# A change to a kernel

A Trainium2 kernel in Tile. Each change is traced through the code before it is run; then its result is given, and at the end why.

## The inputs

From the reference program:

~~~python
D_MODEL = 1024
BATCH = 1
SEQ = 128
DEPTH = 1
DEC_BATCH = 1
DEC_SEQ = 1024
PAST_LEN = 128
GRID_W = 64
MLA_HEADS = 8
Q_RANK = 384
KV_RANK = 256
NOPE_DIM = 64
ROPE_DIM = 32
MLA_V_DIM = 64
ROPE_BASE = 10000.0
Q_BLOCK = 128
MLA_SCALE = (NOPE_DIM + ROPE_DIM) ** -0.5
MLSTM_HEADS = 4
MLSTM_DK = 128
MLSTM_DV = 256
MLSTM_CHUNK = 64
FFN_HIDDEN = ((8 * D_MODEL // 3 + 255) // 256) * 256
EPS = 1e-6
IN_SIZES = (Q_RANK, KV_RANK, ROPE_DIM,
            MLSTM_HEADS * MLSTM_DK, MLSTM_HEADS * MLSTM_DK, MLSTM_HEADS * MLSTM_DV,
            4 * MLSTM_HEADS, MLSTM_HEADS * MLSTM_DV, 2 * D_MODEL)
N_IN = Q_RANK + KV_RANK + ROPE_DIM + 2 * MLSTM_HEADS * MLSTM_DK + 2 * MLSTM_HEADS * MLSTM_DV + 4 * MLSTM_HEADS + 2 * D_MODEL
kernel_name = "hybrid_mla_mlstm_diffusion_step"
~~~

The reference program's inputs, by name, type and shape:

~~~text
x_prompt: float32 [1, 128, 1024]
x_sample: float32 [1, 1024, 1024]
cache_ckv: float32 [1, 1, 128, 256]
cache_krope: float32 [1, 1, 128, 32]
state_C: float32 [1, 1, 2, 4, 256, 128]
state_n: float32 [1, 1, 2, 4, 128]
state_m: float32 [1, 1, 2, 4]
c: float32 [1, 1024]
c_ctx: float32 [1024]
w_mod: float32 [1, 1024, 6144]
b_mod: float32 [1, 6144]
g_norm_mix: float32 [1, 1024]
w_in: float32 [1, 1024, 5808]
b_gates: float32 [1, 16]
g_q_norm: float32 [1, 384]
w_uq: float32 [1, 384, 768]
g_kv_norm: float32 [1, 256]
w_ukv: float32 [1, 256, 1024]
g_mlstm_norm: float32 [1, 1024]
w_o_mla: float32 [1, 512, 1024]
w_o_mlstm: float32 [1, 1024, 1024]
w_out: float32 [1, 1024, 1024]
g_norm_ffn: float32 [1, 1024]
w_ffn_in: float32 [1, 1024, 5632]
w_ffn_out: float32 [1, 2816, 1024]
g_final: float32 [1024]
~~~

## The kernel

This version passes the check below. Parts that the changes do not touch are left out, as marked.

~~~python
import contextlib
import itertools
import numpy as np
import concourse.bass as bass
import concourse.tile as tile
from concourse import mybir
from concourse.masks import make_identity
F32 = mybir.dt.float32
R32 = mybir.dt.float32r
I32 = mybir.dt.int32
AF = mybir.ActivationFunctionType
ALU = mybir.AluOpType
# ... lines 13 to 15 left out
P = 128
D = 1024
KD = 8
TP = 128
TS = 1024
T = TP + TS
NCH = T // P
CW = 384
CHUNKS = [(i * CW, CW) for i in range(T // CW)]
HM = 4
DK = 128
DV = 256
VW = DV + 1
# ... lines 29 to 32 left out
ROPE = 32
AV = 64
QK = NOPE + ROPE
FFN = 2816
NF = FFN // P
HK = NF // 2
# ... lines 39 to 43 left out
GT = T // 2
HT = GT // 2
# ... lines 46 to 48 left out
class K:
# ... lines 50 to 53 left out
    def nm(self, s):
        self.n += 1
        return f"{s}_{self.n}"
    def hi(self, out, in_, scale=None):
        if scale is None:
            i = self.nc.scalar.activation(out, in_, AF.Copy)
        else:
            i = self.nc.scalar.activation(out, in_, AF.Copy, scale=scale)
        return i.ins
    def lo(self, out, in_, hi):
        return self.nc.vector.tensor_sub(out, in_, f32v(hi)).ins
    PB = {("ps1", "mm"): 6, ("ps1", "mx"): 2,
          ("ps2", "mm"): 2, ("ps2", "p1"): 4, ("ps2", "p3"): 2, ("ps3", "mx"): 3, ("ps3", "st"): 2, ("ps3", "pv"): 2, ("ps3", "mm"): 1, ("ps4", "mm"): 6, ("ps4", "m6"): 2}
    def bank(self, pool, tag):
        return pool.tile([P, 512], F32, name=self.nm(tag), tag=tag, bufs=self.PB[(pool.name, tag)])
    def load_w(self, src, kt, w, bufs=None):
        nc = self.nc
        n = kt * w
        raw = self.wp.tile([P, n], F32, name=self.nm("wr"), tag="wr", bufs=self.wb[0])
        nc.sync.dma_start(raw, src)
        h = self.wp.tile([P, n], R32, name=self.nm("wh"), tag="wo", bufs=self.wb[1])
        l = self.wp.tile([P, n], R32, name=self.nm("wl"), tag="wo", bufs=self.wb[1])
        self.hi(h, raw)
        self.lo(l, raw, h)
        return (h.rearrange("p (k f) -> p k f", k=kt), l.rearrange("p (k f) -> p k f", k=kt))
    def mm3(self, out, lhs, rhs, first, last):
        mm = self.nc.tensor.matmul
        mm(out, lhs[0], rhs[0], start=first, stop=False)
        mm(out, lhs[0], rhs[1], start=False, stop=False)
        self.pe = mm(out, lhs[1], rhs[0], start=False, stop=last).ins
    def gemm_tile(self, w, x, evac, pool, tag, chunks=CHUNKS, m=P, f0=0):
        kt = len(x)
        for ci, (c0, cw) in enumerate(chunks):
            ps = self.bank(pool, tag)
            for k in range(kt):
                self.mm3(ps[:m, :cw], (w[0][:, k, f0:f0 + m], w[1][:, k, f0:f0 + m]),
                         (x[k][0][:, c0:c0 + cw], x[k][1][:, c0:c0 + cw]), k == 0, k == kt - 1)
            evac(ps, c0, cw)
# ... lines 92 to 98 left out
        for _ in range(3):
# ... lines 100 to 103 left out
    def row_rstd(self, rbc, acc, n, pool, pp, tag, chunks=CHUNKS):
        nc = self.nc
        for c0, cw in chunks:
            nt = -(-cw // P)
            at = [min(i * P, cw - P) for i in range(nt)]
            st = self.bank(pp, tag)
            for i in range(nt):
                nc.tensor.matmul(st[:, i:i + 1], acc[:, c0 + at[i]:c0 + at[i] + P], self.ones[:, 0:1],
                                 start=True, stop=True)
            r = self.rsqrt(st[:, :nt], nt, n, pool)
            dg = pool.tile([P, nt, P], F32, name=self.nm("dg"), tag="rs_d")
            for i in range(nt):
                nc.vector.tensor_scalar(dg[:, i, :], self.ident, r[:, i:i + 1], None, op0=ALU.mult)
            bc = self.bank(pp, tag)
            for i in range(nt):
                s = slice(i * P - at[i], P)
                nc.tensor.matmul(bc[:, i * P:i * P + P - s.start], self.ones, dg[:, i, s], start=True, stop=True)
            nc.scalar.copy(rbc[:, c0:c0 + cw], bc[:, :cw])
    def sq_acc(self, acc, x, first, pool, w=T, tag="sq", bufs=None):
        nc = self.nc
        if first:
            nc.scalar.activation(acc, x, AF.Square)
        else:
            s = pool.tile([P, w], F32, name=self.nm("sq"), tag=tag, bufs=bufs)
            nc.scalar.activation(s, x, AF.Square)
            nc.vector.tensor_add(acc, acc, s)
    def modulate(self, raw, t, sc, sh, k):
        nc = self.nc
        nc.vector.tensor_scalar(raw[:, :TP], t[:, :TP], sc[:, k, 0:1], sh[:, k, 0:1], op0=ALU.mult, op1=ALU.add)
        nc.vector.tensor_scalar(raw[:, TP:], t[:, TP:], sc[:, k, 1:2], sh[:, k, 1:2], op0=ALU.mult, op1=ALU.add)
    def build(self):
        tc, nc, a, o = self.tc, self.nc, self.a, self.o
        with tc.tile_pool(name="const", bufs=1) as cp, \
# ... lines 137 to 144 left out
            self.mod2 = cp.tile([P, 4, 8, 2], F32, name="mod2")
            self.A1 = cp.tile([P, 8, 2], F32, name="A1")
            self.A2 = cp.tile([P, 8, 2], F32, name="A2")
# ... lines 148 to 156 left out
    def pool(self, name, **kw):
        return self.tc.tile_pool(name=name, bufs=1, reuse_waits="tile", **kw)
    def dram(self):
# ... lines 160 to 166 left out
        self.d_z = t([24, P, T], F32, name="d_z")
        self.d_hm = t([KD, P, T], F32, name="d_hm")
        self.d_qn = t([HA * NOPE, T], F32, name="d_qn")
        self.d_qr = t([HA * ROPE, T], F32, name="d_qr")
        self.d_ko = t([HA * NOPE, NK], F32, name="d_ko")
        self.d_vo = t([HA, P, NCH + 1, AV], F32, name="d_vo")
        self.d_kpe = t([ROPE, T], F32, name="d_kpe")
        self.d_att = [t([P, 2, T], F32, name=f"d_att{k}") for k in range(4)]
# ... lines 175 to 180 stand in the diff
        raws = []
        def load(i):
            src, kt, w = specs[i]
            raw = self.wp.tile([P, kt * w], F32, name=self.nm("wr"), tag="wr", bufs=self.wb[0])
            self.nc.sync.dma_start(raw, src)
            raws.append(raw)
        for i in range(min(ahead, len(specs))):
            load(i)
        if prime:
            yield
        for i, (_, kt, w) in enumerate(specs):
            if i + ahead < len(specs):
                load(i + ahead)
            h, l = (self.wp.tile([P, kt * w], R32, name=self.nm(n), tag="wo", bufs=self.wb[1]) for n in ("wh", "wl"))
            self.last = self.hi(h, raws[i]), self.lo(l, raws[i], h)
            yield (h.rearrange("p (k f) -> p k f", k=kt), l.rearrange("p (k f) -> p k f", k=kt))
    def push(self, gen):
        self.q.append(gen)
    def tick(self, n=1):
        while n and self.q:
            try:
                next(self.q[0])
                n -= 1
            except StopIteration:
                self.q.pop(0)
    def store(self, *args):
        self.stores.append(args)
    def flush(self, keep=0):
        while len(self.stores) > keep:
# ... lines 210 to 212 left out
    def rows(self, rbc, acc, n, pool, pp, tag):
        nc = self.nc
        W = acc.shape[-1]
# ... lines 216 to 235 left out
        return self.arB.tile(list(shape), dt, name=self.nm(name), tag=f"b{i}")
    def M(self, i, shape, name, dt=F32):
        return self.mp.tile(list(shape), dt, name=self.nm(name), tag=f"m{i}")
    def inputs(self):
        es = contextlib.ExitStack
        rb, ps, mm = es(), es(), es()
# ... lines 242 to 247 left out
        self.wp = self.w2.enter_context(self.pool("w"))
        self.wb = (4, 4)
        self.ub = 5
        pp = self.pp = ps.enter_context(self.tc.tile_pool(name="ps1", bufs=1, space=PSUM, reuse_waits="tile"))
# ... lines 252 to 255 left out
        self.sp = mm.enter_context(self.pool("u"))
# ... lines 257 to 276 left out
    def start(self, vp):
        nc, a, pp = self.nc, self.a, self.pp
        es = contextlib.ExitStack()
        sp = es.enter_context(self.pool("s1"))
# ... lines 281 to 283 left out
        XS = ((4, 2), (3, 12))
        X = [[self.slot(XS[i][j], [P, 4, GT], f"x{i}{j}", F32) for j in range(2)] for i in range(2)]
        xv = lambda k, j: X[k // 4][j][:, k % 4]
        def xload(j):
            for k in range(0, KD, 2):
                nc.sync.dma_start(X[k // 4][j][:, k % 4:k % 4 + 2],
                                  a["xT"][k:k + 2, :, j * GT:(j + 1) * GT].rearrange("k p t -> p k t"))
# ... lines 291 to 314 left out
            rw[f] = self.wp.tile([P, D], F32, name=self.nm("wr"), tag="wr", bufs=self.wb[0])
# ... lines 316 to 333 left out
        ar = self.slot(13, [P, 2, T], "ar", F32)
        acc, rbc = ar[:, 0], ar[:, 1]
        wv, vraw = {}, {}
        def vload(i):
            vraw[i] = self.wp.tile([P, 4 * DV], F32, name=self.nm("wr"), tag="wr", bufs=self.wb[0])
# ... lines 339 to 345 left out
            w = [self.wp.tile([P, 4 * DV], R32, name=self.nm(n), tag="wo", bufs=self.wb[1]) for n in ("wh", "wl")]
# ... lines 347 to 384 left out
        ps = {}
# ... lines 386 to 397 left out
        GA, GB = (0, 1, 2, 3, 5, 6), (7, 8, 4)
# ... lines 399 to 439 left out
                if k < KD - 1:
                    rload(f + 2 + i)
                row(f + i)
            rparams(k)
            for j, g in ((0, G0), (1, G1)):
                modk(k, j)
                vk(g, k)
        copy4(1)
# ... lines 448 to 453 stand in the diff
                    if h == 0 and grp is GA:
                        continue
                    for c in grp:
                        vmm(h, c, k)
                    if grp is GB and k in (3, 7) and h + 1 < HM:
                        loadv(h + 1, k // 4)
# ... lines 460 to 467 stand in the diff
        G = self.nc.gpsimd
        (b11, b12), (b21, b22) = X
        sub = lambda o, x, y: G.tensor_tensor(o, x, y, op=ALU.subtract)
        def split(name, src, i, j):
            h, l = self.slot(i, [P, 4, GT], "th"), self.slot(j, [P, 4, GT], "tl")
            self.hop[name] = (h, l)
            self.hi(h, src)
            yield
            self.lo(l, src, h)
            yield
        t1 = self.slot(7, [P, 4, GT], "t1", F32)
        sub(t1, b12, b11)
        yield
        yield
        yield from split("T1", t1, 4, 5)
        sub(b12, b22, b12)
        yield
        sub(b22, b22, t1)
        yield
        yield
        yield from split("T3", b12, 6, 7)
        t4 = xp.tile([P, 4, GT], F32, name="t4")
        sub(t4, b21, b22)
        yield
        yield
        yield from split("T2", b22, 2, 3)
        yield from split("T4", t4, 12, 13)
    def z_lat(self, x):
# ... lines 496 to 498 left out
        def lat_pair(names, ws, sq, acc):
            def dst(g):
                for nm, s in names:
                    if nm not in R:
                        R[nm] = self.M(s, [P, T], nm)
                return [R[nm][:, col(j, g)] for nm, _ in names for j in range(2)]
            def done(g):
# ... lines 506 to 513 left out
        acc = self.M(2, [P, T], "lacc")
# ... lines 515 to 518 left out
        acc = self.M(2, [P, T], "lacc")
# ... lines 520 to 531 left out
    def z_qk(self, h, x):
        nc, a, pp = self.nc, self.a, self.pp
        t = []
        def dst(g):
            if not t:
                t.extend(self.M(s, [P, T], n) for s, n in zip((0, 1) if h % 2 else (3, 5), ("qr", "kr")))
            return [t[i][:, j * GT + g * HT:j * GT + (g + 1) * HT] for i in range(2) for j in range(2)]
# ... lines 539 to 558 left out
    def z_big(self, p, x):
        nc = self.nc
        z = {}
        def dst(g):
            z[g] = self.M((0, 1)[g] if p % 2 else (3, 5)[g], [P, 2, 2, HT], "zo")
            return [z[g][:, i, j] for i in range(2) for j in range(2)]
        def done(g):
# ... lines 566 to 573 left out
    def background(self):
        nc, a = self.nc, self.a
        W = 512
        ms = self.bp.tile([P, 2, 32, 2], F32, name="ms")
        ws, old = {}, []
        def load(i):
            ws[i] = self.M(4 if i % 2 else 2, [P, 2, W], "wm")
            e, n = i // 16, 2 * (i % 16)
            nc.sync.dma_start(ws[i], a["wm2"][n:n + 2, :, e * W:(e + 1) * W].rearrange("n p k -> p n k"))
        def acc():
# ... lines 584 to 615 left out
        ka, kb, c0, c1 = (t[:, i] for i in range(4))
# ... lines 617 to 621 left out
        nc.gpsimd.tensor_tensor(ka, ka, c0, op=ALU.mult)
# ... lines 623 to 628 left out
    def gates(self):
        nc, a, o, pp = self.nc, self.a, self.o, self.pp
        V, S = nc.vector, nc.scalar
        M = self.M(4, [P, T], "g")
# ... lines 633 to 637 left out
        I, F, A, U, L, Z, N, E = (g() for _ in range(8))
        sel, sm, GB, SB = g(17), g(1, 8), g(2), g(18)
# ... lines 640 to 653 left out
        V.tensor_scalar(F, F, bf, None, op0=ALU.add)
        S.activation(A, F, AF.Abs)
        S.activation(A, A, AF.Exp, scale=-1.0)
        V.tensor_scalar(U, A, 1.0, None, op0=ALU.add)
# ... lines 658 to 663 left out
        V.scalar_tensor_tensor(F, F, 0.0, L, op0=ALU.min, op1=ALU.subtract)
        for r, st, _ in dirs:
            V.tensor_tensor_scan(A[r][:, ::st], self.ones[r], F[r][:, ::st], 0.0, op0=ALU.mult, op1=ALU.add)
        yield
        V.scalar_tensor_tensor(I, I, bi, A, op0=ALU.add, op1=ALU.subtract)
        for r, st, _ in dirs:
            V.tensor_tensor_scan(F[r][:, ::st], Z[r], I[r][:, ::st], NEG, op0=ALU.add, op1=ALU.max)
        nc.gpsimd.memset(GB, 0.0)
        for r, _, e in dirs:
# ... lines 673 to 678 left out
        ps = self.bank(pp, "mx")
        nc.tensor.matmul(ps[0:8, 0:18], sel[:, 9:17], SB, start=True, stop=True)
        V.tensor_copy(gb, ps[0:8, 0:18])
        G, bl = gb[:, 0:9], gb[:, 9:18]
# ... lines 683 to 690 left out
        ps = self.bank(pp, "mx")
        nc.tensor.matmul(ps[0:NR, 0:9], selT, mc, start=True, stop=True)
        V.scalar_tensor_tensor(SB[:, 0:9], ps[0:NR, 0:9], 1.0, sel[:, 0:9], op0=ALU.mult, op1=ALU.mult, accum_out=mr)
        V.tensor_scalar(L, F, mr, None, op0=ALU.max)
# ... lines 695 to 703 left out
        for r, _, e in dirs:
# ... lines 705 to 719 left out
        raw = []
# ... lines 721 to 725 left out
        ld = []
# ... lines 727 to 741 left out
        t, self.half = self.half[:, 1], None
# ... lines 743 to 747 left out
        self.half, self.sn = None, 0
# ... lines 749 to 751 left out
        ws = self.wstream(specs)
        w = next(ws)
        cc, cch, ccl = (self.sp.tile([P, 2, P], dt, name=n, tag="u2", bufs=self.ub)
                        for n, dt in (("cc", F32), ("cch", R32), ("ccl", R32)))
# ... lines 756 to 807 left out
            def evac(ps, c0, cw):
                nc.scalar.activation(t[:, c0:c0 + cw], ps[:, :cw], AF.Copy, scale=SCALE)
# ... lines 810 to 843 left out
    def z2(self, mm):
# ... lines 845 to 850 left out
        with self.pool("ml", side="right") as mp, self.tc.tile_pool(name="ps2", bufs=1, space=PSUM, reuse_waits="tile") as pp:
# ... lines 852 to 863 left out
                def load(i=i):
                    if i >= 0 and steps[i][3]:
                        sg[i] = []
                        for g in range(2):
                            c = steps[i][1]
                            sg[i].append(mp.tile([P, 4, P], F32, name=self.nm("sg"), tag="sg", bufs=4))
                            nc.sync.dma_start(sg[i][g], self.d_z[4 * g:4 * g + 4, :, c * P:(c + 1) * P].rearrange("f p t -> p f t"))
                    if i + 3 < n:
                        ld[i + 3] = self.mload(i + 3, *steps[i + 3], mp)
                    self.flush(2)
# ... lines 874 to 901 left out
    def mload(self, i, d, c, carried, second, mp):
# ... lines 903 to 913 left out
        if carried:
            Q = mp.tile([P, HM, P], F32, name=self.nm("Q"), tag="Q", bufs=3)
            eng.dma_start(Q, self.d_q[c])
            W = self.wp.tile([P, HM, P], F32, name=self.nm("W"), tag="ws", bufs=3)
# ... lines 918 to 921 left out
        G = nc.gpsimd
        r = 64 * d + c
        h4 = lambda t: t.rearrange("p (h t) -> p h t", h=HM)
        last = c == (NCH - 1 if d == 0 else 1)
# ... lines 926 to 945 left out
        V = self.Vt[c]
# ... lines 947 to 949 left out
        mm = nc.tensor.matmul
# ... lines 951 to 1014 left out
        G = self.nc.sync
# ... lines 1016 to 1049 left out
    def attention(self):
        tc, nc, a = self.tc, self.nc, self.a
        self.e3 = contextlib.ExitStack()
        pp = self.e3.enter_context(tc.tile_pool(name="ps3", bufs=1, space=PSUM, reuse_waits="tile"))
        with tc.tile_pool(name="at", bufs=1, reuse_waits="tile") as ap:
# ... lines 1055 to 1082 left out
            for i, (h, b) in enumerate(units):
# ... lines 1084 to 1088 left out
                U = self.unit(h, b)
# ... lines 1090 to 1135 left out
        g, c0 = c // 2, c % 2 * HT
# ... lines 1137 to 1145 left out
        self.yt = self.e2.enter_context(self.pool("yt", side="right"))
# ... lines 1147 to 1153 left out
        raw = []
# ... lines 1155 to 1170 left out
    def o_mlstm(self):
        nc = self.nc
        ws = self.wstream([(self.a["w_om"][f], KD, P) for f in range(KD)], 2, prime=True)
        next(ws)
        yield
        for f in range(KD):
            w = next(ws)
            for c0, cw in CHUNKS:
                ps = self.bank(self.pp, "mm")
                z = self.ap.tile([P, CW], F32, name=self.nm("t2"), tag="t2", bufs=2)
# ... lines 1181 to 1189 left out
    def maxima(self, h, b):
        nc, pp = self.nc, self.pp
        q, k, _ = self.sets[h % 2]
# ... lines 1193 to 1218 left out
    def scores(self, U, c):
        nc, ap = self.nc, self.ap
        q, k, _ = self.sets[U["h"] % 2]
# ... lines 1222 to 1237 left out
        G = nc.gpsimd
# ... lines 1239 to 1266 left out
    def output(self, U):
# ... lines 1268 to 1276 left out
        rh = ap.tile([P, 2], R32, name=self.nm("rh"), tag="rh", bufs=2)
        rl = ap.tile([P, 2], F32, name=self.nm("rl"), tag="rl", bufs=2)
        nc.vector.tensor_copy(rh[:, :nt], rd[:, :nt])
        self.lo(rl[:, :nt], rd[:, :nt], rh[:, :nt])
        for t in range(nt):
            for e, x in enumerate((f32v(rh), rl)):
# ... lines 1283 to 1287 left out
        t2 = ap.tile([AV, 256], F32, name=self.nm("av"), tag="av", bufs=2)
        nc.scalar.copy(t2[:, :n], pv[AV:, :n])
        nc.vector.tensor_add(t2[:, :n], t2[:, :n], pv[0:AV, :n])
        nc.vector.tensor_mul(t2[:, :n], t2[:, :n], pv[0:AV, 256:256 + n])
        at = ap.tile([AV, 2, 256], R32, name=self.nm("ao"), tag="ao", bufs=2)
        self.hi(at[:, 0, :n], t2[:, :n])
        self.lo(at[:, 1, :n], t2[:, :n], at[:, 0, :n])
        r = AV * (h % 2)
        nc.sync.dma_start(self.d_att[h // 2][r:r + AV, :, U["q0"]:U["q0"] + n], f32v(at[:, :, :n]))
    def take(self, shape, name, dt=R32, pool=None):
        i = next(i for i, s in enumerate(self.slots) if pool is None or s[0].name == pool)
        s = self.slots.pop(i)
        t = s[0].tile(list(shape), dt, name=self.nm(name), tag=s[1])
        self.slot_of[id(t)] = s, t
        return t, s
    def free(self, s):
        self.slots.append(s)
    def merge(self):
# ... lines 1306 to 1315 stand in the diff
                q.dma_start(sa, self.d_z[8 + f])
                t2 = ap.tile([P, T], F32, name=self.nm("t2"), tag=f"t2{f % 2}")
                q.dma_start(t2, self.d_t2[f])
                return sa, t2
            W, FL, ps = self.W, {}, self.ps
            FL[0] = fload(0, nc.scalar)
            for g in (1, 0):
                self.aload(3, g, ap.tile([P, 2, GT], R32, name=f"att3{g}"))
            FL[1] = fload(1)
            for f in range(KD):
                if f > 1:
# ... lines 1327 to 1416 stand in the diff
            if lo < hi:
                c = slice(lo - c0, hi - c0)
# ... lines 1419 to 1426 stand in the diff
        s = lambda: wp.tile([P, 4, P], F32, name=self.nm("ws"), tag="ws", bufs=3)
        def split(src):
            t = wp.tile([P, 2, 4, P], R32, name=self.nm("wo"), tag="wo", bufs=self.wb[1])
            self.ea = self.hi(t[:, 0], src)
            self.lo(t[:, 1], src, t[:, 0])
            return t
# ... lines 1433 to 1450 stand in the diff
            t = self.wp.tile([P, KD, P], F32, name=self.nm("wr"), tag="wr", bufs=self.wb[0])
            self.ld = nc.sync.dma_start(t, a.rearrange("p (k f) -> p k f", k=KD)).ins
            r.append(t)
# ... lines 1454 to 1483 stand in the diff
                    done(g)
# ... lines 1485 to 1528 stand in the diff
        G = nc.gpsimd
        B = {}
        def room(n):
            while len(self.slots) < n + self.reserve:
                yield
        def load(i, j):
            yield from room(3)
            B[i, j] = []
            for k0, n in self.KS:
                t, s = self.take([P, n, HT], "gr", F32)
                c = g * GT + j * HT
                nc.sync.dma_start(t, self.d_g[i * HK + k0:i * HK + k0 + n, :, c:c + HT].rearrange("k p t -> p k t"))
                B[i, j].append((t, s))
        def split(name, x, last=False):
            o = []
            for (t, s), (k0, n) in zip(x, self.KS):
                yield from room(2)
                (h, s0), (l, s1) = self.take([P, n, HT], "xh"), self.take([P, n, HT], "xl")
                self.hi(h, t)
                self.lo(l, t, h)
                o.append((h, l, s0, s1))
                if last:
                    self.free(s)
                yield
            self.out[g, name] = o
        def sub(o, x, y, free=None):
            for (a, _), (b, _), (c, _) in zip(o, x, y):
                G.tensor_tensor(a, b, c, op=ALU.subtract)
                if free:
                    self.free(free.pop(0)[1])
                yield
# ... lines 1560 to 1564 left out
        t1 = [self.take([P, n, HT], "t1", F32) for k0, n in self.KS]
# ... lines 1566 to 1577 left out
    OUT = (("A11", "B11"), ("S1", "T1"), ("S2", "T2"), ("S3", "T3"), ("A12", "B21"), ("S4", "B22"), ("A22", "T4"))
    def out_w(self):
        nc, a = self.nc, self.a
        steps = [(w, p) for _ in range(2) for w, _ in self.OUT for p in range(KD // 2)]
        raws = []
        def load(i):
            w, p = steps[i]
            if w[0] == "A":
                src = a["w_fo"][2 * p + int(w[1]) - 1][:, (int(w[2]) - 1) * HK * P:int(w[2]) * HK * P]
            else:
                src = self.d_w[p, int(w[1]) - 1]
            r = []
            for k0, n in ((0, 8), (8, 3)):
                t = self.wp.tile([P, n * P], F32, name=self.nm("wr"), tag="wr", bufs=self.wb[0])
                nc.sync.dma_start(t, src[:, k0 * P:(k0 + n) * P])
                r.append(t)
            raws.append(r)
# ... lines 1595 to 1602 left out
                t = self.wp.tile([P, 2, n * P], R32, name=self.nm("wo"), tag="wo", bufs=self.wb[1])
# ... lines 1604 to 1607 left out
    def ffn_out(self):
        nc, sp, pp = self.nc, self.sp, self.pp
        add = nc.vector.tensor_add
        ws = self.out_w()
        for g in range(2):
            acc = sp.tile([P, GT], F32, name=self.nm("acc"), tag="uu", bufs=3)
            D = {}
# ... lines 1615 to 1624 left out
            def done(p, e, j):
                f, c = 2 * p + e, g * GT + j * HT
                x1 = sp.tile([P, HT], F32, name=self.nm("x1"), tag="sa", bufs=2)
# ... lines 1628 to 1631 left out
            for i, (_, nm) in enumerate(self.OUT):
# ... lines 1633 to 1637 left out
                X = self.out.pop((g, nm))
                if i == 0:
                    D = {p: self.take([P, 4, HT], "d", F32) for p in range(KD // 2)}
                self.reserve = KD // 2 if g == 0 and i > 4 else 0
                for p in range(KD // 2):
# ... lines 1643 to 1645 left out
                    for (h, l, _, _), (k0, n) in zip(X, self.KS):
                        for q in range(n):
                            self.mm3(b, w[k], (h[:, q], l[:, q]), k == 0, k == HK - 1)
                            k += 1
                    d = [D[p][0][:, q] for q in range(4)]
                    if i < 2:
                        nc.scalar.copy(d[i], b)
                    elif i == 2:
                        add(d[2], d[0], b)
                        add(d[1], d[1], d[2])
                    elif i == 3:
                        add(d[2], d[2], b)
                        add(d[3], d[1], b)
                        done(p, 1, 1)
                    elif i == 4:
                        add(d[0], d[0], b)
                        done(p, 0, 0)
                    elif i == 5:
                        add(d[1], d[1], b)
                        done(p, 0, 1)
                    else:
                        add(d[2], d[2], b)
                        done(p, 1, 0)
                    for _ in range(2):
                        if not (g == 0 and i < 5 and (1, "B11") in self.out):
                            next(self.builds, None)
                for h, l, s0, s1 in X:
                    self.free(s0)
                    self.free(s1)
                if i == 5:
                    final(1)
# ... lines 1677 to 1697 stand in the diff
def build(tc, a, o):
    K(tc, a, o).build()
def _blocks(w, cols):
    k = w.shape[0] // P
    return [np.ascontiguousarray(w[:, c].reshape(k, P, -1).transpose(1, 0, 2)).reshape(P, -1) for c in cols]
def layout(inp):
    g = {k: np.asarray(v) for k, v in inp.items()}
    f = np.float32
    d = {}
    x = np.concatenate([g["x_prompt"][0], g["x_sample"][0]], 0)
    d["xT"] = x.T.reshape(KD, P, T)
    d["cT"] = np.stack([g["c_ctx"], g["c"][0]], 1).reshape(KD, P, 2).transpose(1, 0, 2)
    wm = g["w_mod"][0]
    d["wm1"] = np.stack([np.concatenate([wm[:, c:c + 256], wm[:, D + c:D + c + 256]], 1).reshape(2, 4, P, 512)
                         .transpose(0, 2, 1, 3).reshape(2, P, 2048) for c in range(0, 768, 256)])
    d["wm3"] = np.stack([wm[:, c:c + P].T for k in range(6, KD) for c in (k * P, D + k * P)])
    d["wm2"] = wm[:, 2048:].T.reshape(32, P, D)
# ... lines 1715 to 1735 left out
    sp = np.zeros((D, P), f)
# ... lines 1737 to 1740 left out
    tiles = lambda m, n=P: np.stack(_blocks(m, [slice(i, i + n) for i in range(0, m.shape[1], n)]))
# ... lines 1742 to 1763 left out
    d["w_fo"] = tiles(g["w_ffn_out"][0])
# ... lines 1765 to 1769 left out
    half = ROPE // 2
# ... lines 1771 to 1799 left out
~~~

## The check

Each version is built for the chip and then run in the instruction-level simulator with its race detector on. The run must end, and the outputs must be finite and agree with the reference within bounds. A version can fail by a data race, a semaphore race, a deadlock, NaN or inf, wrong values, a read of memory that it has not written, or a refusal by the build. The simulator fills memory that was never written with NaN and refuses most reads of bytes that still belong to an earlier tile. Tile gives a tile its slot at its first write; tiles of one tag take their slots in the order in which the code first writes them, while other ready work may be reordered; a deadlock over slots is found when the kernel is built. The race detector takes semaphore waits and drains, with what follows from them, as order. Queue order serves between TensorE's matmuls and transposes, except in the row-tile case below; on another engine it does not order a compute instruction's write after an earlier compute instruction's read, whatever the distance. It also counts as data races, when nothing orders them, two engines on one PSUM bank and 32-partition quadrant, reads included; two matmuls from different row tiles of one tiling mode into one bank and quadrant; and two Pool instructions in which different Q7 cores both read or both write the same 16 partitions, the cores being counted from each operand's start partition. A wait on an engine's compute instruction covers its earlier compute instructions. Most reads of SBUF or PSUM bytes last written under another tensor's name are refused, padding included.

## Change 1, to the kernel above

~~~diff
--- before.py
+++ after.py
@@ -175,6 +175,7 @@
         self.d_t2 = t([KD, P, T], F32, name="d_t2")
         self.d_x1 = t([KD, P, T], F32, name="d_x1")
         self.d_w = t([KD // 2, 4, P, HK * P], F32, name="d_w")
+        self.d_wo = t([KD // 2, 4, P, 4 * P], F32, name="d_wo")
         self.d_g = t([NF, P, T], F32, name="d_g")
     V_GMIX, V_GFFN, V_GFIN, V_GML, V_GQ, V_GKV, V_BG = 0, 8, 16, 24, 32, 35, 37
     def wstream(self, specs, ahead=2, prime=False):
@@ -448,6 +449,8 @@
         es.close()
         xp = es.enter_context(self.pool("x"))
         self.push(self.t_ops(X, xp))
+        pre = self.prep(lambda p, f: a["w_o"][p + 4 * f], 4, self.d_wo,
+                        [xp.tile([P, 1024], F32, name=n) for n in ("pr", "ps")])
         for h in range(HM):
             for grp in (GA, GB):
                 for k in range(KD):
@@ -460,8 +463,13 @@
                     if h and grp is GA:
                         with self.tc.issue_after(self.last[0]), self.tc.issue_after(self.last[1]):
                             self.tick()
+                    elif grp is GB:
+                        with self.tc.issue_after(self.last[0]), self.tc.issue_after(self.last[1]):
+                            next(pre, None)
                 for c in grp:
                     vout(h, c)
+        for _ in pre:
+            pass
         self.drain()
         es.close()
     def t_ops(self, X, xp):
@@ -1306,10 +1314,12 @@
         tc, nc, a = self.tc, self.nc, self.a
         pool = lambda n, **kw: tc.tile_pool(name=n, bufs=1, reuse_waits="tile", **kw)
         self.es = es = contextlib.ExitStack()
-        self.ub = 4
+        self.ub = 5
         yp = es.enter_context(pool("y", side="right"))
-        self.slots = [(yp, f"y{i}") for i in range(16)]
-        y = [[self.take([P, 2, GT], "y") for _ in range(KD)] for g in range(2)]
+        self.slots = [(yp, f"y{i}") for i in range(24)]
+        y = [[[self.take([P, 4, HT], "y", F32) for _ in range(2)] for _ in range(2)] for _ in range(2)]
+        self.out = {}
+        self.builds = self.both(*(self.y_ops(g, y[g]) for g in (1, 0)))
         with pool("ma") as ap:
             def fload(f, q=nc.sync):
                 sa = ap.tile([P, T], F32, name=self.nm("sa"), tag=f"sa{f % 2}")
@@ -1327,90 +1337,207 @@
                     W.append(self.load_w(a["w_oa"][f], 4, P))
                     FL[f] = fload(f)
                 sa, t2 = FL[f]
-                def evac(p, c0, cw):
-                    c = slice(c0, c0 + cw)
-                    yt = y[c0 // GT][f][0]
-                    yc = slice(c0 % GT, c0 % GT + cw)
-                    nc.vector.tensor_mul(sa[:, c], sa[:, c], p[:, :cw])
-                    nc.vector.tensor_add(t2[:, c], t2[:, c], sa[:, c])
-                    self.hi(yt[:, 0, yc], t2[:, c])
-                    self.lo(yt[:, 1, yc], t2[:, c], yt[:, 0, yc])
                 for c in (2, 3, 0, 1):
                     self.products(f, c, (3,) if f < 2 else range(4))
-                    evac(ps.pop((f, c)), c * HT, HT)
+                    t = slice(c * HT, c * HT + HT)
+                    nc.vector.tensor_mul(sa[:, t], sa[:, t], ps.pop((f, c))[:, :HT])
+                    nc.vector.tensor_add(y[c // 2][f // 4][c % 2][0][:, f % 4], t2[:, t], sa[:, t])
+                    if f > 3 and (0, "T1") not in self.out:
+                        next(self.builds)
+            while (0, "T1") not in self.out:
+                next(self.builds)
         self.e3.close()
         pp = self.pp = es.enter_context(tc.tile_pool(name="ps4", bufs=1, space=PSUM, reuse_waits="tile"))
         self.w2.close()
         self.wp = es.enter_context(pool("w2"))
         self.wb = (4, 6)
-        ar = es.enter_context(pool("ar"))
         self.sp = es.enter_context(pool("st"))
-        self.slots += [(ar, f"a{i}") for i in range(7)] + [(self.yt, f"t{i}") for i in range(6)]
+        self.slots += [(self.yt, f"t{i}") for i in range(6)]
         for k in range(KD):
             nc.vector.tensor_scalar(self.A2[:, k, :], self.mod2[:, 2, k, :], 1.0,
                                     self.vec[:, self.V_GFFN + k:self.V_GFFN + k + 1], op0=ALU.add, op1=ALU.mult)
-        raw = self.w_out(0, y[0])
-        h2 = self.h2_ops(0, *raw)
-        raw = self.w_out(1, y[1])
-        self.h2 = [h2, self.h2_ops(1, *raw)]
-    def w_out(self, g, y):
-        nc, a, sp = self.nc, self.a, self.sp
-        blk = [[self.take([P, 4, HT], "x1", F32) for _ in range(2)] for _ in range(2)]
-        acc = sp.tile([P, GT], F32, name=self.nm("acc"), tag="uu", bufs=3)
-        ops = [(y[k][0][:, 0], y[k][0][:, 1]) for k in range(KD)]
-        for f in range(KD):
-            w = self.load_w(a["w_o"][f], KD, P)
-            xo = sp.tile([P, GT], F32, name=self.nm("xo"), tag="sa", bufs=2)
-            nc.sync.dma_start(xo, a["xT"][f][:, g * GT:(g + 1) * GT])
-            def evac(p, c0, cw):
-                b = blk[f // 4][c0 // HT][0]
-                self.residual(b[:, f % 4], p, xo[:, c0:c0 + cw], self.mod2[:, 0, f], g * GT + c0, cw)
-                self.sq_acc(acc[:, c0:c0 + cw], b[:, f % 4], f == 0, sp, cw, "u2", self.ub)
-                nc.sync.dma_start(self.d_x1[f, :, g * GT + c0:g * GT + c0 + cw], b[:, f % 4])
-            self.gemm_tile(w, ops, evac, self.pp, "mm", chunks=[(0, HT), (HT, HT)])
-        for k in range(KD):
-            self.free(y[k][1])
-        return blk, acc
-    def h2_ops(self, g, blk, acc):
+        self.w_out()
+    def both(self, *gens):
+        gens = list(gens)
+        while gens:
+            for g in list(gens):
+                if next(g, gens) is gens:
+                    gens.remove(g)
+                yield
+    def room(self, n):
+        while len(self.slots) < n:
+            yield
+    def operand(self, key, t, s=None):
+        yield from self.room(2)
+        (h, s0), (l, s1) = self.take([P, 4, HT], "xh"), self.take([P, 4, HT], "xl")
+        self.hi(h, t)
+        yield
+        self.lo(l, t, h)
+        self.out[key] = (h, l, (s0, s1))
+        if s:
+            self.free(s)
+        yield
+    def y_ops(self, g, B):
+        sub = lambda o, x, y: self.nc.gpsimd.tensor_tensor(o, x, y, op=ALU.subtract)
+        ((b11, s11), (b12, s12)), ((b21, s21), (b22, s22)) = B
+        yield from self.operand((g, "B11"), b11)
+        yield from self.room(1)
+        t1, st1 = self.take([P, 4, HT], "t1", F32)
+        sub(t1, b12, b11)
+        self.free(s11)
+        yield
+        yield from self.operand((g, "T1"), t1)
+        sub(t1, b22, t1)
+        sub(b12, b22, b12)
+        yield
+        yield from self.operand((g, "T2"), t1)
+        yield from self.operand((g, "T3"), b12, s12)
+        sub(t1, b21, t1)
+        yield from self.operand((g, "B21"), b21, s21)
+        yield from self.operand((g, "B22"), b22, s22)
+        yield from self.operand((g, "T4"), t1, st1)
+    def operand_of(self, g, nm):
+        n = 0
+        while (g, nm) not in self.out:
+            next(self.builds)
+            n += 1
+            assert n < 100, (g, nm, len(self.slots))
+        return self.out[g, nm]
+    def wo_w(self):
+        nc, a = self.nc, self.a
+        steps = [(w, p) for w, _ in self.OUT for p in range(0, KD // 2, 2)]
+        raws = []
+        def load(i):
+            w, p = steps[i]
+            if w[0] == "A":
+                f, c = p + 4 * (int(w[1]) - 1), 512 * (int(w[2]) - 1)
+                src = a["w_o"][f:f + 2, :, c:c + 512]
+            else:
+                src = self.d_wo[p:p + 2, int(w[1]) - 1]
+            t = self.wp.tile([P, 2, 512], F32, name=self.nm("wr"), tag="wr", bufs=self.wb[0])
+            nc.sync.dma_start(t, src.rearrange("q p c -> p q c"))
+            raws.append(t)
+        load(0)
+        load(1)
+        for i in range(len(steps)):
+            if i + 2 < len(steps):
+                load(i + 2)
+            r = raws.pop(0)
+            for q in range(2):
+                t = self.wp.tile([P, 2, 4, P], R32, name=self.nm("wo"), tag="wo", bufs=self.wb[1])
+                x = r[:, q].rearrange("p (k f) -> p k f", k=4)
+                self.hi(t[:, 0], x)
+                self.lo(t[:, 1], x, t[:, 0])
+                yield t
+    def w_out(self):
+        nc, a, sp, pp = self.nc, self.a, self.sp, self.pp
+        add, G = nc.vector.tensor_add, nc.gpsimd
+        ws = self.wo_w()
+        acc = [sp.tile([P, GT], F32, name=self.nm("acc"), tag="uu", bufs=3) for _ in range(2)]
+        blk = [{} for _ in range(2)]
+        self.h2 = [{}, {}]
+        self.ready2 = set()
+        X = {}
+        def xload(i):
+            e, j = {3: (1, 1), 4: (0, 0), 5: (0, 1), 6: (1, 0)}[i]
+            for g in range(2):
+                X[i, g] = self.take([P, 4, HT], "xt", F32)
+                c = g * GT + j * HT
+                nc.sync.dma_start(X[i, g][0], a["xT"][4 * e:4 * e + 4, :, c:c + HT].rearrange("f p t -> p f t"))
+        def step(i, g, p, b):
+            D = blk[g]
+            d = [D[q][0][:, p] if q in D else None for q in range(4)]
+            if i < 2:
+                nc.scalar.copy(d[i], b)
+            elif i == 2:
+                add(d[2], d[0], b)
+                G.tensor_tensor(d[1], d[1], d[2], op=ALU.add)
+            else:
+                q = {3: 3, 4: 0, 5: 1, 6: 2}[i]
+                add(d[q], d[1] if i == 3 else d[q], b)
+                if i == 3:
+                    add(d[2], d[2], b)
+                e, j = q // 2, q % 2
+                f, c = p + 4 * e, g * GT + j * HT
+                self.residual(d[q], d[q], X[i, g][0][:, p], self.mod2[:, 0, f], c, HT)
+                r = acc[g][:, j * HT:(j + 1) * HT]
+                if i in (3, 4) and p == 0:
+                    nc.scalar.activation(r, d[q], AF.Square)
+                else:
+                    s = sp.tile([P, HT], F32, name=self.nm("sq"), tag="u2", bufs=self.ub)
+                    nc.scalar.activation(s, d[q], AF.Square)
+                    G.tensor_tensor(r, r, s, op=ALU.add)
+                nc.sync.dma_start(self.d_x1[f, :, c:c + HT], d[q])
+        def half(g, j):
+            self.row_rstd(acc[g][:, j * HT:(j + 1) * HT], acc[g][:, j * HT:(j + 1) * HT], D, sp, pp, "m6", chunks=[(0, HT)])
+            self.ready2.add((g, j))
+        for i, (_, nm) in enumerate(self.OUT):
+            ops = [self.operand_of(g, nm) for g in range(2)]
+            if i < 4:
+                for g in range(2):
+                    blk[g][i] = self.take([P, 4, HT], "x1", F32)
+            if 2 <= i < 6:
+                xload(i + 1)
+            w = {}
+            for g, p in [(g, p) for p in range(4) for g in range(2)] if i < 6 else [(g, p) for g in range(2) for p in range(4)]:
+                if p not in w:
+                    w[p] = next(ws)
+                b = self.bank(pp, "mm")[:, :HT]
+                h, l, _ = ops[g]
+                for k in range(4):
+                    self.mm3(b, (w[p][:, 0, k], w[p][:, 1, k]), (h[:, k], l[:, k]), k == 0, k == 3)
+                step(i, g, p, b)
+                next(self.builds, None)
+                if i == 6 and p == 3:
+                    half(g, 0)
+            for g in range(2):
+                for s in ops[g][2]:
+                    self.free(s)
+                if i > 2:
+                    self.free(X.pop((i, g))[1])
+            if i == 5:
+                for g in range(2):
+                    half(g, 1)
+                self.builds = itertools.chain(self.builds, self.both(*(self.h2_ops(g, blk[g], acc[g]) for g in range(2))))
+    def h2_ops(self, g, D, acc):
         nc = self.nc
-        V, G = nc.vector, nc.gpsimd
-        self.row_rstd(acc, acc, D, self.sp, self.pp, "m6", chunks=[(0, HT), (HT, HT)])
-        B = [[blk[i][j] for j in range(2)] for i in range(2)]
-        for j in range(2):
-            for k in range(KD):
-                x = B[k // 4][j][0][:, k % 4]
+        sub = lambda o, x, y: nc.gpsimd.tensor_tensor(o, x, y, op=ALU.subtract)
+        def modulate(e, j):
+            while (g, j) not in self.ready2:
+                yield
+            for p in range(4):
+                k = 4 * e + p
+                x = D[2 * e + j][0][:, p]
                 r = acc[:, j * HT:(j + 1) * HT]
                 t0 = g * GT + j * HT
                 for lo, hi, s in ((t0, min(t0 + HT, TP), 0), (max(t0, TP), t0 + HT, 1)):
                     if lo < hi:
                         c = slice(lo - t0, hi - t0)
-                        V.scalar_tensor_tensor(x[:, c], x[:, c], self.A2[:, k, s:s + 1], r[:, c], op0=ALU.mult, op1=ALU.mult)
+                        nc.vector.scalar_tensor_tensor(x[:, c], x[:, c], self.A2[:, k, s:s + 1], r[:, c], op0=ALU.mult, op1=ALU.mult)
                         nc.scalar.activation(x[:, c], x[:, c], AF.Identity, bias=self.mod2[:, 1, k, s:s + 1])
-        op = {}
-        def split(name, src):
-            (h, s0), (l, s1) = self.take([P, 4, HT], "th"), self.take([P, 4, HT], "tl")
-            self.hi(h, src)
-            self.lo(l, src, h)
-            op[name] = (h, l, (s0, s1))
-        (b11, s11), (b12, s12), (b21, s21), (b22, s22) = B[0] + B[1]
+                if p % 2:
+                    yield
+        ((b12, s12), (b11, s11)), ((b22, s22), (b21, s21)) = (D[0], D[1]), (D[2], D[3])
+        yield from modulate(0, 1)
+        yield from self.operand((g, "h11"), b11)
+        yield from modulate(1, 1)
+        yield from self.operand((g, "h21"), b21)
+        yield from modulate(0, 0)
+        yield from self.room(1)
         t1, st1 = self.take([P, 4, HT], "t1", F32)
-        split("B11", b11)
-        G.tensor_tensor(t1, b12, b11, op=ALU.subtract)
+        sub(t1, b12, b11)
         self.free(s11)
-        split("T1", t1)
-        G.tensor_tensor(b12, b22, b12, op=ALU.subtract)
-        G.tensor_tensor(t1, b22, t1, op=ALU.subtract)
-        split("T2", t1)
-        split("T3", b12)
-        self.free(s12)
-        split("B22", b22)
-        self.free(s22)
-        G.tensor_tensor(t1, b21, t1, op=ALU.subtract)
-        split("T4", t1)
-        self.free(st1)
-        split("B21", b21)
+        yield
+        yield from self.operand((g, "t1"), t1)
+        yield from modulate(1, 0)
+        sub(t1, b22, t1)
+        sub(b12, b22, b12)
+        yield from self.operand((g, "t2"), t1)
+        yield from self.operand((g, "t3"), b12, s12)
+        sub(t1, b21, t1)
         self.free(s21)
-        return op
+        yield from self.operand((g, "h22"), b22, s22)
+        yield from self.operand((g, "t4"), t1, st1)
     def residual(self, out, p, x, g, c0, cw):
         nc = self.nc
         for lo, hi, j in ((c0, min(c0 + cw, TP), 0), (max(c0, TP), c0 + cw, 1)):
@@ -1419,8 +1546,8 @@
                 nc.vector.scalar_tensor_tensor(out[:, c], p[:, c], g[:, j:j + 1], x[:, c],
                                                op0=ALU.mult, op1=ALU.add)
     ORDER = (("A11", "B11"), ("S2", "T2"), ("S1", "T1"), ("S3", "T3"), ("A12", "B21"), ("S4", "B22"), ("A22", "T4"))
-    NA = 3
-    def w_ops(self, ra, ru):
+    EARLY = (("A11", "B11"), ("A12", "B21"), ("S1", "T1"), ("S2", "T2"), ("S3", "T3"), ("S4", "B22"), ("A22", "T4"))
+    def w_ops(self, ra, ru, order):
         nc, wp = self.nc, self.wp
         G = nc.gpsimd
         a11, a12, a21, a22 = ra[:, 0:4], ra[:, 4:8], ru[:, 0:4], ru[:, 4:8]
@@ -1433,18 +1560,13 @@
         s1, s2 = s(), s()
         G.tensor_tensor(s1, a21, a22, op=ALU.add)
         G.tensor_tensor(s2, s1, a11, op=ALU.subtract)
-        yield split(a11)
-        yield split(s2)
-        yield split(s1)
-        s3 = s()
-        G.tensor_tensor(s3, a11, a21, op=ALU.subtract)
-        yield split(s3)
-        yield split(a12)
-        s4 = s()
-        G.tensor_tensor(s4, a12, s2, op=ALU.subtract)
-        yield split(s4)
-        yield split(a22)
-    def pair(self, src, x, groups, dst, done, free=None, mid=None, tick=0):
+        src = {"A11": a11, "A12": a12, "A22": a22, "S1": s1, "S2": s2}
+        for w, _ in order:
+            if w in ("S3", "S4"):
+                src[w] = s()
+                G.tensor_tensor(src[w], *((a11, a21) if w == "S3" else (a12, s2)), op=ALU.subtract)
+            yield split(src[w])
+    def pair(self, src, x, groups, dst, done, free=None, tick=0, order=ORDER):
         nc, sp = self.nc, self.sp
         r = []
         for a in src:
@@ -1454,30 +1576,35 @@
         m1, u2, d = {}, {}, {}
         def add(*args):
             self.ev = nc.vector.tensor_add(*args).ins
-        for i, w in enumerate(self.w_ops(*r)):
-            nm = self.ORDER[i][1]
-            if i == 2 and mid:
-                mid()
+        for i, w in enumerate(self.w_ops(*r, order)):
+            nm = order[i][1]
             for g in groups:
                 h, l = x(nm, g)
                 b = self.bank(self.pp, "mm")[:, :HT]
                 for k in range(4):
                     self.mm3(b, (w[:, 0, k], w[:, 1, k]), (h[:, k], l[:, k]), k == 0, k == 3)
-                if i == 0:
+                if nm == "B11":
                     m1[g] = sp.tile([P, HT], F32, name=self.nm("m1"), tag="u2", bufs=self.ub)
                     nc.scalar.copy(m1[g], b)
-                elif i == 1:
+                    continue
+                if g not in d and nm != "T2":
+                    d[g] = dst(g)
+                if nm == "T2":
                     u2[g] = sp.tile([P, HT], F32, name=self.nm("u2"), tag="u2", bufs=self.ub)
                     add(u2[g], m1[g], b)
-                elif i == 2:
-                    d[g] = dst(g)
-                    add(d[g][1], u2[g], b)
-                elif i == 3:
+                    if order is self.EARLY:
+                        nc.gpsimd.tensor_tensor(d[g][1], d[g][1], u2[g], op=ALU.add)
+                elif nm == "T1":
+                    if order is self.EARLY:
+                        nc.scalar.copy(d[g][1], b)
+                    else:
+                        add(d[g][1], u2[g], b)
+                elif nm == "T3":
                     add(d[g][2], u2[g], b)
                     add(d[g][3], d[g][1], b)
-                elif i == 4:
+                elif nm == "B21":
                     add(d[g][0], m1[g], b)
-                elif i == 5:
+                elif nm == "B22":
                     add(d[g][1], d[g][1], b)
                 else:
                     add(d[g][2], d[g][2], b)
@@ -1485,44 +1612,56 @@
             if free:
                 free(nm)
             self.tick(tick)
-    def ffn_in(self, p, groups, last):
+    H2 = {"B11": "h11", "B21": "h21", "B22": "h22", "T1": "t1", "T2": "t2", "T3": "t3", "T4": "t4"}
+    def ffn_in(self, p):
         nc, sp = self.nc, self.sp
         t = {}
+        last = p == NF - 1
         def dst(g):
             t[g] = [sp.tile([P, GT], F32, name=self.nm(n), tag=n, bufs=m) for n, m in (("sa", 2), ("uu", 3))]
-            return [y[:, j * HT:(j + 1) * HT] for y in t[g] for j in range(2)]
+            return [y[:, j * HT:(j + 1) * HT] for y in t[g] for j in (1, 0)]
         def done(g):
             sa, uu = t[g]
             nc.scalar.activation(sa, sa, AF.Silu)
             nc.gpsimd.tensor_tensor(uu, uu, sa, op=ALU.mult)
             nc.sync.dma_start(self.d_g[p, :, g * GT:(g + 1) * GT], uu)
+        def x(nm, g):
+            if p:
+                return self.h2[g][nm]
+            self.h2[g][nm] = self.operand_of(g, self.H2[nm])
+            next(self.builds, None)
+            return self.h2[g][nm][:2]
         def free(nm):
-            for g in groups:
+            for g in range(2):
                 for s in self.h2[g][nm][2]:
                     self.free(s)
-        self.pair([self.a["w_ff"][2 * p + i] for i in range(2)], lambda nm, g: self.h2[g][nm][:2], groups, dst, done,
-                  free=free if last else None, tick=2 if last else 1)
-    def prep(self):
-        nc, sp = self.nc, self.sp
+        self.pair([self.a["w_ff"][2 * p + i] for i in range(2)], lambda nm, g: x(nm, g)[:2], (0, 1), dst, done,
+                  free=free if last else None, tick=2 if last else 1, order=self.ORDER if p else self.EARLY)
+    def prep(self, src, n, dst, tiles=None):
+        nc = self.nc
         G = nc.gpsimd
+        slots = []
+        if tiles is None:
+            tiles, slots = zip(*(self.take([P, 1024], "pr", F32) for _ in range(2)))
+        tr, ts = (t.rearrange("p (a c) -> p a c", a=4) for t in tiles)
         for p in range(KD // 2):
-            for c0 in range(0, HK * P, 256):
-                n = min(256, HK * P - c0)
-                r = sp.tile([P, 2, 2, 256], F32, name=self.nm("pr"), tag="pr")
-                with self.tc.issue_after(self.ld):
+            for c0 in range(0, n * P, 256):
+                m = min(256, n * P - c0)
+                with self.tc.issue_after(self.ld) if slots else contextlib.nullcontext():
                     for f in range(2):
-                        nc.sync.dma_start(r[:, f, :, :n], self.a["w_fo"][2 * p + f].rearrange("p (h c) -> p h c", h=2)[:, :, c0:c0 + n])
+                        nc.sync.dma_start(tr[:, 2 * f:2 * f + 2, :m], src(p, f).rearrange("p (h c) -> p h c", h=2)[:, :, c0:c0 + m])
                 yield
-                s = sp.tile([P, 4, 256], F32, name=self.nm("ps"), tag="ps")
-                a11, a12, a21, a22 = (r[:, f, h, :n] for f in range(2) for h in range(2))
-                s1, s2, s3, s4 = (s[:, i, :n] for i in range(4))
+                a11, a12, a21, a22 = (tr[:, i, :m] for i in range(4))
+                s1, s2, s3, s4 = (ts[:, i, :m] for i in range(4))
                 G.tensor_tensor(s1, a21, a22, op=ALU.add)
                 G.tensor_tensor(s2, s1, a11, op=ALU.subtract)
                 yield
                 G.tensor_tensor(s3, a11, a21, op=ALU.subtract)
                 G.tensor_tensor(s4, a12, s2, op=ALU.subtract)
-                nc.sync.dma_start(self.d_w[p][:, :, c0:c0 + n].rearrange("s p c -> p s c"), s[:, :, :n])
+                nc.sync.dma_start(dst[p][:, :, c0:c0 + m].rearrange("s p c -> p s c"), ts[:, :, :m])
                 yield
+        for s in slots:
+            self.free(s)
     KS = ((0, 4), (4, 4), (8, 3))
     def out_ops(self, g):
         nc = self.nc
@@ -1677,21 +1816,20 @@
             final(0)
             for p in range(KD // 2):
                 self.free(D[p][1])
+    PREP = 2
     def ffn(self):
-        nc, a, sp, pp = self.nc, self.a, self.sp, self.pp
+        a = self.a
         self.q = []
-        todo = [(p, (0,)) for p in range(self.NA)] + [(p, (1,)) for p in range(self.NA)] + \
-            [(p, (0, 1)) for p in range(self.NA, NF)]
-        for i, (p, g) in enumerate(todo):
-            if i == 6:
-                self.push(self.prep())
-            if i == len(todo) - 1:
+        for p in range(NF):
+            if p == self.PREP:
+                self.push(self.prep(lambda p, f: a["w_fo"][2 * p + f], HK, self.d_w))
+            if p == NF - 1:
                 self.drain()
                 self.out = {}
                 self.reserve = KD // 2
                 self.builds = itertools.chain(self.out_ops(0), self.out_ops(1))
                 self.push(self.builds)
-            self.ffn_in(p, g, i == len(todo) - 1)
+            self.ffn_in(p)
         self.ffn_out()
         self.es.close()
         self.e2.close()
~~~

### Trace

1. Hunks in order.
- `dram`: adds `d_wo` [4, 4, 128, 512] fp32.
- `start`: a `prep` generator for `w_o` on tiles "pr", "ps" [128, 1024] in pool "x", ticked in the GB groups and drained at the end.
- `merge`: `ub` 5; pool "y" with 24 tags; `y[g][e][j]` as fp32 [128, 4, 288]; `y_ops` interleaved by `both`; pool "ar" removed.
- New `room`, `operand`, `y_ops`, `wo_w`, Strassen-form `w_out` (tags "wr", "wo", "uu", "u2"; banks "mm", "m6"); `h2_ops` as a generator.
- `EARLY` order; `w_ops`, `pair` keyed by name.
- `ffn_in` on both groups, `dst` in order (1, 0).
- `prep` takes `src, n, dst, tiles`.
- `ffn` loops p = 0..21, `PREP = 2`.

2. `prep` for `w_o`. n = 4, c0 = 0, 256, m = 256. `w_o[f]` is [128, 1024], halves are k 0..3 and 4..7; a11, a12 come from row tile p, a21, a22 from p + 4. `wo_w` loads A with `f = p + 4*(r-1)`, `c = 512*(c-1)`, and S from `d_wo[p:p+2, s-1]`: the same pairing. All 4×4×512 columns of `d_wo` are written before `for _ in pre` ends. `tr` and `ts` are single tiles rewritten each trip, ordered by Tile's tile tracking. Space: 8 KiB more in pool "x"; the total there cannot be formed from the printed lines.

3. Slot size. [P, 4, 288] fp32 is 4608 B; the old [P, 2, 576] was also 4608 B. Pool "y" goes 16 → 24 tags while "ar" (7) goes, a net gain of 4608 B later; "u2" gains 1152 B; tags "pr" and "ps" leave `sp`, 2×4096 B. The FFN phase shrinks by 2432 B. During "ma" the pool is 8×4608 = 36,864 B larger, with `e3` and `w2` still open. The attention pools are left out, so this sum stays open.

4. Are `y` tiles read before being written? `next(self.builds)` starts at f = 4, c = 2. `both` alternates g = 1, 0. Ticks 1 to 4 (f = 4): hi and lo of B11 for each g, reading `y[g][0][0]`, complete after f = 3. Ticks 5, 6: `sub(t1, b12, b11)` on e = 0. Ticks 7 to 10: T1 hi, lo; tick 10 sets (0, "T1") at f = 6, c = 3 and ticking stops. For g = 1 the generator rests at the yield after lo (tick 9), so `sub(t1, b22, t1)` is not traced until `w_out`, after f = 7 has written e = 1. Closed by the guard `(0, "T1") not in self.out`.

5. Slot count. Start 24 − 8 = 16. Each g takes B11 (2), t1 (1), T1 (2) and frees s11: 16 − 8 = 8, plus 6 "yt" = 14. i = 0: `blk` −2 → 12; eight ticks, four per g: subs, T2 hi (−2), lo, T3 hi (−2) → 4; free B11 +4 → 8. i = 1: `blk` → 6; T3 lo frees s12 (→ 8), B21 hi (→ 4), lo frees s21 (→ 6), B22 hi (→ 2); free T1 → 6. i = 2: `blk` → 4, `xload(3)` → 2; B22 lo frees → 4, T4 hi → 0, lo frees st1 → 2; free T2 → 6. i = 3: `blk` → 4, xload → 2; end +4 +2 → 8. i = 4: 6 → 12. i = 5: 10 → 16. No `take` meets an empty list, and each freed tile's readers are traced before reuse.

6. Algebra of `w_out`. d0 = M1; d1 = S1T1; d2 = M1 + S2T2 = U2; d1 = U2 + S1T1. At i = 3, `add(d[3], d[1], b)` gives C22 (e 1, j 1), d2 = U2 + S3T3. i = 4: d0 += A12B21, C11. i = 5: d1 += S4B22, C12. i = 6: d2 += A22·T4 with T4 = B21 − T2, C21. `xload`'s map {3:(1,1), 4:(0,0), 5:(0,1), 6:(1,0)} matches q. In `y_ops`, T2 = b22 − T1, T3 = b22 − b12, T4 = b21 − T2, each before its source is freed. `acc` is first written at i = 3 (j = 1) and i = 4 (j = 0), p = 0; `half(g,1)` follows i = 5, `half(g,0)` follows i = 6.

7. Tag "wo", 6 buffers, 4096 B each. At i = 6, g = 0 takes four weight tiles that g = 1 reuses: four live, under 6. "wr": three live of 4. "mm" banks are each consumed within the step; at i = 3 both readers are VectorE, with one PSUM input each. GpSimd operands are all SBUF, starting at partition 0.

8. Exhausted `builds`. After i = 2 `next(self.builds, None)` is harmless, and `operand_of` finds keys without calling `next`. `self.out` keys "B11" to "T4" are cleared by `self.out = {}` at p = 21.

9. `h2_ops` swaps columns: b11 = D[1] (e0, j1), b12 = D[0], b21 = D[3], b22 = D[2]. `modulate(e, j)` uses `D[2e+j]`. `dst` order (1, 0) maps d[0], d[2] to j = 1, consistent with the swap. `modulate(1,0)` waits on `ready2`, set after D[2] is final. The `d_x1` stores are traced before the in-place modulate, a tracked write after read. Slots: 16 − h11, h21 (8) = 8; T4 and X freed +6 = 14; t1 −2 +2; t1, t2, t3 operands −12 → 2 with s12, s21 frees +4 → 6; h22 −4 +2 → 4; t4 −4, then +2. Tightest point: 0, and `room(2)` is met. Final: 30 − 28 = 2 free, exactly what `prep` takes at p = 2. Are both st1 freed by then? `operand` frees in the same `next` that sets `out`, and p = 0 needs both t4. Slot size 4608 ≥ 4096.

10. EARLY order. B11: m1. B21: `dst(g)`, d0 = m1 + b. T1: copy to d1. T2: u2, then d1 += u2 on GpSimd. T3, B22, T4 as before. `done` follows the final else. Tag "u2": m1 and u2 for two groups, 4 of 5. Tag "ws", 3 buffers: s1, s2, then s3 at step 5, s4 at step 6 takes s1's slot, released at step 3.

11. Tag "uu", 3 buffers: could it deadlock? acc0 and acc1 hold two. At p = 0, B21, `dst(0)` and `dst(1)` allocate uu0, uu1, but a slot is given at first write. `d = [sa j1, sa j0, uu j1, uu j0]`; uu is first written at T3 (`d[g][2]`). T3 for g needs operand t3, traced after `modulate(1,0)`, the last read of `acc[g]`. uu0 takes the third slot; uu1 needs acc0 or acc1 released, and their last readers depend only on earlier work. Cleared by that ordering. Tag "sa", 2 buffers: `w_out` no longer uses it, so sa0 and sa1 fit. `rsqrt` and "rs_d" tags are unchanged.

12. `ffn`: `prep` has 4×6×3 = 72 ticks, at 7 per p from p = 2, done by p = 12, freeing 2 slots; `drain` at p = 21 covers any rest. `issue_after(self.ld)` points to an earlier load, so no cycle. `out_ops` waits with `room`; total slots 30 against 29 before.

13. Weighing. No printed line gives a fault. Open items: SBUF in the merge phase (+36,864 B, step 3) and pool "x" (+8 KiB). The riskiest new access is the early read of `y` in `y_ops`, closed by `if f > 3 and (0, "T1") not in self.out`; next is the "uu" slot, closed by first write at T3. The forecast is a pass, with a refusal for space the main alternative.

Verdict before the run: it passes the check (chance of passing: 66 in 100).

### Result

The version passed the check.

## Why change 1 passed

A near version read memory that it had not written, or went out of bounds:

~~~text
RuntimeError: Attempt to read data for sbuf tensor y_2985_15103 (id: 1968) accessed memory that's potentially conflicting with
  - hm1_9364 (line 1172, 
~~~

From that version to this one:

~~~diff
--- before.py
+++ after.py
@@ -1343,5 +1343,5 @@
                     nc.vector.tensor_mul(sa[:, t], sa[:, t], ps.pop((f, c))[:, :HT])
                     nc.vector.tensor_add(y[c // 2][f // 4][c % 2][0][:, f % 4], t2[:, t], sa[:, t])
-                    if f > 3:
+                    if f > 3 and (0, "T1") not in self.out:
                         next(self.builds)
             while (0, "T1") not in self.out:
~~~

`y_ops` is traced while `merge` still fills `y`, and a read traced ahead of its write gets no wait on it. Each `tensor_add` writes one slice, `y[c // 2][f // 4][c % 2][0][:, f % 4]`, so the tiles with e = 1 are complete only after f = 7.

`both` alternates g = 1, 0, four ticks per f from f = 4. The first five steps of each generator (B11 hi, lo, `sub(t1, b12, b11)`, T1 hi, lo) need only the e = 0 tiles. Tick 10, at f = 6, c = 3, sets `(0, "T1")`, and `if f > 3 and (0, "T1") not in self.out` stops the ticks there. The sixth step, `sub(t1, b22, t1)`, waits for `w_out`.

With `if f > 3` alone, tick 11 (f = 6, c = 0) traces that subtraction for g = 1. It reads all four slices of `b22`, and slice 3 is unwritten until f = 7. Tick 12 does the same for g = 0.

The rule comes from the check, and the message shows a case of it: most reads of bytes that still belong to an earlier tile are refused, here `y_2985_15103` over `hm1_9364`. The message does not say which `y` tile; likely a `b22`. The chip was not run.

The trace in hindsight. Step 4 decided it: its tick count and its guard are the line that the near version lacks.

Step 9 has one false count: "16 − h11, h21 (8) = 8". The eight ticks at i = 6 reach only h11, so the count runs 16, 12, 18 after the frees, then 14 after h21. The later figures stand.

Step 2 rested on the `w_o` layout, which is left out, and steps 2 and 3 left the space sums open. The pass settles these: pool "x" (+8 KiB) and the merge phase (+36,864 B) fit, the values agree, and tag "uu" gave no deadlock.

To carry over. When a generator is ticked inside the loop that fills its input tiles slice by slice, count the ticks by hand and find the first step that reads a whole tile with a slice still unwritten at its tick. Check that a guard stops the ticks before that step until the last slice has been written.
